# Earlier loads and row preparation across the five unit boundaries: start-up rows, the y/z prefetch in units 2 to 4, the ple weights and gate bias, and the order of background steps

A Trainium2 kernel in Tile, reviewed for correctness before it was run.

## The reference

~~~python
import math
import jax, jax.numpy as jnp
from jax import lax
import numpy as np
D_MODEL = 1024
BATCH = 1
SEQ = 4096
DEPTH = 1
D_PLE = 256
D_MIX = D_MODEL
D_CONV = D_MIX // 2
D_SGU = D_MIX - D_CONV
CONV_GROUPS = 8
CONV_WIDTH = 31
N_SGU_HEADS = 8
SGU_HEAD_DIM = D_SGU // N_SGU_HEADS
CHUNK = 128
LN_EPS = 1e-5
ALPHA = (2 * DEPTH) ** 0.25
BETA = (8 * DEPTH) ** -0.25
D_IN = 3 * D_CONV + 3 * D_SGU
kernel_name = "hybrid_conformer_conv_chunked_sgu_deepnorm"
def _layer_norm(x, g, b):
    xf = x.astype(jnp.float32)
    mu = jnp.mean(xf, axis=-1, keepdims=True)
    var = jnp.mean(jnp.square(xf - mu), axis=-1, keepdims=True)
    y = (xf - mu) * lax.rsqrt(var + LN_EPS)
    return (y * g.astype(jnp.float32) + b.astype(jnp.float32)).astype(x.dtype)
def _causal_depthwise_conv(a, w, b):
    out = lax.conv_general_dilated(
        a, w[:, None, :].astype(a.dtype),
        window_strides=(1,),
        padding=[(CONV_WIDTH - 1, 0)],
        dimension_numbers=("NWC", "WIO", "NWC"),
        feature_group_count=a.shape[-1])
    return out + b
def _conformer_conv_branch(a_val, a_gate, a_z, conv_w, conv_b, ln_g, ln_b):
    a = a_val * jax.nn.sigmoid(a_gate)
    a = _causal_depthwise_conv(a, conv_w, conv_b)
    a = jax.nn.silu(_layer_norm(a, ln_g, ln_b))
    return a * jax.nn.silu(a_z)
def _chunked_sgu_branch(b_u, b_v, b_z, ln_g, ln_b, w_s, b_s):
    bsz, seq, _ = b_u.shape
    u = jax.nn.gelu(b_u, approximate=False)
    v = _layer_norm(jax.nn.gelu(b_v, approximate=False), ln_g, ln_b)
    vh = v.reshape(bsz, seq // CHUNK, CHUNK, N_SGU_HEADS, SGU_HEAD_DIM)
    mask = jnp.tril(jnp.ones((CHUNK, CHUNK), dtype=bool))
    w = jnp.where(mask[None], w_s, jnp.zeros((), w_s.dtype))
    sv = jnp.einsum("hts,bcshd->bcthd", w, vh)
    sv = sv + jnp.transpose(b_s)[None, None, :, :, None]
    sv = sv.reshape(bsz, seq, D_SGU)
    return (u * sv) * jax.nn.silu(b_z)
def setup_inputs(seed: int = 0) -> dict:
    key = jax.random.key(seed)
    ks = jax.random.split(key, 20)
    f32 = jnp.float32
    nrm = lambda k, shape, s: jax.random.normal(k, shape, f32) * s
    return {
        "x": nrm(ks[0], (BATCH, SEQ, D_MODEL), 1.0),
        "p": nrm(ks[1], (DEPTH, BATCH, SEQ, D_PLE), 1.0),
        "ln_emb_g": 1.0 + nrm(ks[2], (D_MODEL,), 0.02),
        "ln_emb_b": nrm(ks[3], (D_MODEL,), 0.02),
        "w_in": nrm(ks[4], (DEPTH, D_MODEL, D_IN), D_MODEL ** -0.5),
        "conv_w": nrm(ks[5], (DEPTH, CONV_WIDTH, D_CONV), CONV_WIDTH ** -0.5),
        "conv_b": nrm(ks[6], (DEPTH, D_CONV), 0.02),
        "conv_ln_g": 1.0 + nrm(ks[7], (DEPTH, D_CONV), 0.02),
        "conv_ln_b": nrm(ks[8], (DEPTH, D_CONV), 0.02),
        "sgu_ln_g": 1.0 + nrm(ks[9], (DEPTH, D_SGU), 0.02),
        "sgu_ln_b": nrm(ks[10], (DEPTH, D_SGU), 0.02),
        "w_s": nrm(ks[11], (DEPTH, N_SGU_HEADS, CHUNK, CHUNK), CHUNK ** -0.5),
        "b_s": 1.0 + nrm(ks[12], (DEPTH, N_SGU_HEADS, CHUNK), 0.02),
        "w_out": nrm(ks[13], (DEPTH, D_MIX, D_MODEL), BETA * D_MIX ** -0.5),
        "post_ln_g": 1.0 + nrm(ks[14], (DEPTH, D_MODEL), 0.02),
        "post_ln_b": nrm(ks[15], (DEPTH, D_MODEL), 0.02),
        "w_ple": nrm(ks[16], (DEPTH, D_PLE, D_MODEL), D_PLE ** -0.5),
        "w_ple_gate": nrm(ks[17], (DEPTH, D_MODEL, D_MODEL), D_MODEL ** -0.5),
        "b_ple_gate": nrm(ks[18], (DEPTH, D_MODEL), 0.02),
    }
def reference(x, p, ln_emb_g, ln_emb_b, w_in, conv_w, conv_b, conv_ln_g, conv_ln_b,
              sgu_ln_g, sgu_ln_b, w_s, b_s, w_out, post_ln_g, post_ln_b,
              w_ple, w_ple_gate, b_ple_gate):
    splits = [D_CONV, 2 * D_CONV, 3 * D_CONV, 3 * D_CONV + D_SGU, 3 * D_CONV + 2 * D_SGU]
    h = _layer_norm(x, ln_emb_g, ln_emb_b)
    for i in range(DEPTH):
        proj = jnp.einsum("bsd,de->bse", h, w_in[i])
        a_val, a_gate, a_z, b_u, b_v, b_z = jnp.split(proj, splits, axis=-1)
        y_a = _conformer_conv_branch(a_val, a_gate, a_z, conv_w[i], conv_b[i],
                                     conv_ln_g[i], conv_ln_b[i])
        y_b = _chunked_sgu_branch(b_u, b_v, b_z, sgu_ln_g[i], sgu_ln_b[i], w_s[i], b_s[i])
        y = jnp.concatenate([y_a, y_b], axis=-1)
        mix = jnp.einsum("bse,ed->bsd", y, w_out[i])
        h = _layer_norm(ALPHA * h + mix, post_ln_g[i], post_ln_b[i])
        pe = jnp.einsum("bsk,kd->bsd", p[i], w_ple[i])
        gate = jax.nn.sigmoid(jnp.einsum("bsd,de->bse", h, w_ple_gate[i]) + b_ple_gate[i])
        h = h + gate * pe
    return h
_first_inputs = setup_inputs
def setup_inputs(seed=0):
    import zlib
    import numpy as np
    out = dict(_first_inputs(seed))
    spreads = {}
    factors = {'ln_emb_g': 3.013,
     'ln_emb_b': 3.255,
     'conv_b': 8.0,
     'conv_ln_g': 8.0,
     'conv_ln_b': 8.0,
     'sgu_ln_g': 8.0,
     'sgu_ln_b': 8.0,
     'b_s': 8.0,
     'post_ln_g': 3.197,
     'post_ln_b': 3.19,
     'b_ple_gate': 8.0}
    for name, (base, spread) in spreads.items():
        noise = np.random.default_rng([zlib.crc32(name.encode()), seed]).standard_normal(out[name].shape)
        drawn = base * np.exp(spread * noise) if base else spread * noise
        out[name] = __import__('jax').numpy.asarray(drawn.astype(out[name].dtype))
    for name, factor in factors.items():
        out[name] = (out[name] * factor).astype(out[name].dtype)
    return out
_narrow_inputs = setup_inputs
def setup_inputs(seed=0):
    out = dict(_narrow_inputs(seed))
    wider = {'conv_ln_g': 11.63,
     'conv_ln_b': 12.0,
     'sgu_ln_g': 6.43,
     'sgu_ln_b': 6.14,
     'b_s': 4.39,
     'post_ln_g': 3.27,
     'post_ln_b': 3.26,
     'b_ple_gate': 9.54}
    for name, times in wider.items():
        mean = out[name].mean()
        out[name] = (mean + times * (out[name] - mean)).astype(out[name].dtype)
    return out
_drawn_inputs = setup_inputs
def setup_inputs(seed=0):
    import zlib
    import numpy as np
    out = dict(_drawn_inputs(seed))
    spreads = {}
    factors = {}
    for name, (base, spread) in spreads.items():
        noise = np.random.default_rng([zlib.crc32(name.encode()), seed]).standard_normal(out[name].shape)
        drawn = base * np.exp(spread * noise) if base else spread * noise
        out[name] = __import__('jax').numpy.asarray(drawn.astype(out[name].dtype))
    for name, factor in factors.items():
        out[name] = (out[name] * factor).astype(out[name].dtype)
    return out
~~~

## The kernel before

This version passed the check below.

~~~python
from contextlib import ExitStack
import concourse.bass as bass
import concourse.tile as tile
from concourse import mybir
from concourse.masks import make_identity
from concourse._compat import with_exitstack
F32 = mybir.dt.float32
F32R = mybir.dt.float32r
AF = mybir.ActivationFunctionType
ALU = mybir.AluOpType
ADD, SUB, MUL = ALU.add, ALU.subtract, ALU.mult
PSUM = bass.MemoryType.PSUM
DRAM = bass.MemoryType.DRAM
P = 128
S = 4096
D = 1024
KT = D // P
TB = 512
NB = S // TB
C = 512
CT = C // P
W31 = 31
NE = 16
SB = 1024
NS = S // SB
HALO = NE - 1
NH = 8
HD = C // NH
NP = S // (2 * P)
EPS = 1e-5
ALPHA = 2.0 ** 0.25
ORDER = (1, 5, 6, 3, 7, 2, 4)
ROW = {1: 0, 2: 1, 3: 2, 4: 3, 5: 4, 6: 5, 7: 6}
class Background:
    def __init__(self):
        self.items = []
    def add(self, gen):
        self.items.append(gen)
    def step(self, n):
        while n > 0 and self.items:
            try:
                next(self.items[0])
                n -= 1
            except StopIteration:
                self.items.pop(0)
    def drain(self):
        while self.items:
            self.step(1)
@with_exitstack
def hybrid_layer_kernel(
    ctx: ExitStack,
    tc: tile.TileContext,
    x: bass.AP,
    pT: bass.AP,
    wq: bass.AP,
    wp: bass.AP,
    ws: bass.AP,
    cw: bass.AP,
    cb: bass.AP,
    erow: bass.AP,
    srow: bass.AP,
    crow: bass.AP,
    prow: bass.AP,
    grow: bass.AP,
    bsv: bass.AP,
    out: bass.AP,
):
    nc = tc.nc
    dma = nc.sync.dma_start
    act = nc.scalar.activation
    tt = nc.vector.tensor_tensor
    ptt = nc.gpsimd.tensor_tensor
    stt = nc.vector.scalar_tensor_tensor
    ID = AF.Identity
    const = ctx.enter_context(tc.tile_pool(name="const", bufs=1))
    dram = ctx.enter_context(tc.tile_pool(name="dram", bufs=1, space=DRAM))
    pool = ctx.enter_context(tc.tile_pool(name="pool", bufs=1))
    psum = ctx.enter_context(tc.tile_pool(name="psum", bufs=1, space=PSUM))
    def wtile(name):
        return pool.tile([P, 4, C], F32R, tag="w", name=name, bufs=14)
    def big(shape, name, dt=F32):
        return pool.tile(shape, dt, tag="big", name=name, bufs=7)
    def atile(name):
        return pool.tile([P, 4, P], F32R, tag="a", name=name, bufs=14)
    def utile(shape, name, dt=F32):
        return pool.tile(shape, dt, tag="u", name=name, bufs=7)
    def pbank(tag, name, bufs=1):
        return psum.tile([P, C], F32, tag=tag, name=name, bufs=bufs)
    def sbank(name):
        return pbank("S", name, 2)
    def quad(t):
        return t.rearrange("p (k x) -> p k x", k=4)
    def flat(t):
        return t.rearrange("p k x -> p (k x)")
    ident = const.tile([P, P], F32, name="ident")
    make_identity(nc, ident)
    nhalf = const.tile([P, 2], F32, name="nhalf")
    nc.gpsimd.memset(nhalf, -0.5)
    cw_sb = const.tile([P, CT, W31], F32, name="cw_sb")
    cs_sb = const.tile([P, CT, NE], F32, name="cs_sb")
    cb_sb = const.tile([P, CT], F32, name="cb_sb")
    bs_sb = const.tile([P, NH], F32, name="bs_sb")
    hT = [dram.tile([2, P, D], F32, name=f"hT{p}") for p in range(NP)]
    zT = [dram.tile([2, P, D], F32, name=f"zT{p}") for p in range(NP)]
    qD = [dram.tile([P, 7, C], F32, name=f"qD{p}") for p in range(NP)]
    aD = [dram.tile([CT, P, 2, SB // 2], F32, name=f"aD{b}") for b in range(NS)]
    cD = [dram.tile([CT, P, SB // P, 2, P // 2], F32, name=f"cD{b}") for b in range(NS)]
    uD = [dram.tile([4, P, C], F32, name=f"uD{b}") for b in range(NB)]
    ybD = [dram.tile([2, P, C], F32, name=f"ybD{p}") for p in range(NP)]
    azD = [dram.tile([2, P, C], F32, name=f"azD{p}") for p in range(NP)]
    twD = [None] + [dram.tile([7, P, 4, C], F32, name=f"twD{u}") for u in range(1, 5)]
    def pair(t):
        return t.rearrange("j p d -> p j d")
    def moments(halves, mv):
        st = pool.tile([P, 2, 6], F32, tag="st", name="st", bufs=4)
        for i, h in enumerate(halves):
            nc.vector.bn_stats(st[:, i, :], h)
        nc.vector.bn_aggr(mv, st[:, 0 : len(halves), :])
    def mvtile(n):
        t = pool.tile([P, 2, 2], F32, tag="mv", name="mv", bufs=6)
        return t[:, 0:n, :]
    def scale_bias(mv):
        n = mv.shape[1]
        nb = pool.tile([P, 2], F32, tag="nb", name="nb", bufs=6)
        nc.vector.tensor_scalar(mv[:, :, 1], mv[:, :, 1], EPS, None, op0=ADD)
        ptt(mv[:, :, 1], mv[:, :, 1], nhalf[:, 0:n], op=ALU.pow)
        for j in range(n):
            nc.gpsimd.tensor_scalar(
                nb[:, j : j + 1], mv[:, j, 0:1], mv[:, j, 1:2], -1.0, op0=MUL, op1=MUL
            )
        return nb
    def split_weight(stg):
        hi, lo = wtile("whi"), wtile("wlo")
        for c in range(2):
            cs = slice(2 * c, 2 * c + 2)
            act(hi[:, cs], stg[:, cs], ID)
            tt(lo[:, cs], stg[:, cs], hi[:, cs].bitcast(F32), op=SUB)
        return hi, lo
    def combos(u):
        for c in range(4):
            q = big([P, 4, C], "bq")
            for i in range(2):
                for j in range(2):
                    dma(q[:, 2 * i + j], wq[u, i, j][:, c])
            yield
            for n, k in ((1, 0), (2, 2), (3, 3)):
                dma(twD[u][ROW[n]][:, c], q[:, k])
            ptt(q[:, 0], q[:, 1], q[:, 0], op=SUB)
            dma(twD[u][ROW[5]][:, c], q[:, 0])
            yield
            ptt(q[:, 1], q[:, 3], q[:, 1], op=SUB)
            dma(twD[u][ROW[7]][:, c], q[:, 1])
            yield
            ptt(q[:, 3], q[:, 3], q[:, 0], op=SUB)
            dma(twD[u][ROW[6]][:, c], q[:, 3])
            yield
            ptt(q[:, 2], q[:, 2], q[:, 3], op=SUB)
            dma(twD[u][ROW[4]][:, c], q[:, 2])
            yield
    def load_first():
        stg = {}
        for ij in ((0, 0), (0, 1), (1, 1), (1, 0)):
            stg[ij] = big([P, 4, C], "wst")
            for c in range(2):
                cs = slice(2 * c, 2 * c + 2)
                dma(stg[ij][:, cs], wq[0][ij][:, cs])
        return stg
    def first_operands(W, stg):
        b11, b12, b22, b21 = (stg[ij] for ij in ((0, 0), (0, 1), (1, 1), (1, 0)))
        def sub(dst, a, b):
            for c in range(2):
                cs = slice(2 * c, 2 * c + 2)
                tt(dst[:, cs], a[:, cs], b[:, cs], op=SUB)
        W[1] = split_weight(b11)
        sub(b11, b12, b11)
        W[5] = split_weight(b11)
        W[3] = split_weight(b22)
        sub(b12, b22, b12)
        sub(b22, b22, b11)
        W[6] = split_weight(b22)
        W[7] = split_weight(b12)
        W[2] = split_weight(b21)
        sub(b21, b21, b22)
        W[4] = split_weight(b21)
    def left(src, eng):
        hi, lo = atile("ahi"), atile("alo")
        act(hi, src, ID)
        eng.tensor_tensor(lo, src, hi.bitcast(F32), op=SUB)
        return hi, lo
    def left_kept(p, L):
        qa, qb = big([P, 4, C], "qa"), big([P, 3, C], "qb")
        dma(qa, qD[p][:, 0:4])
        dma(qb, qD[p][:, 4:7])
        yield
        for i, n in enumerate(ORDER):
            L[n] = left(quad((qa[:, i] if i < 4 else qb[:, i - 4])), nc.gpsimd)
            yield
    def rows_left(L, rows, keep=None):
        zq = big([P, 4, C], "zq") if keep is not None else None
        def put(n, src):
            if keep is not None:
                dma(keep[:, ORDER.index(n)], flat(src))
        def turn(n, j, half):
            tp = sbank("tp")
            for kk in range(4):
                k = 4 * half + kk
                nc.tensor.transpose(
                    out=tp[:, kk * P : (kk + 1) * P], in_=rows[:, j, k * P : (k + 1) * P],
                    identity=ident,
                )
            if keep is not None:
                act(zq[:, n], tp, ID)
            return quad(tp)
        t21 = turn(2, 1, 0)
        if keep is None:
            a21 = utile([P, 4, P], "a21")
            act(a21, t21, ID)
        else:
            a21 = quad(zq[:, 2])
        yield
        t22 = turn(3, 1, 1)
        s1 = utile([P, 4, P], "s1")
        tt(s1, t22, a21, op=ADD)
        put(5, s1)
        L[5] = left(s1, nc.gpsimd)
        yield
        L[4] = left(t22, nc.vector)
        yield
        t11 = turn(0, 0, 0)
        L[1] = left(t11, nc.vector)
        yield
        s2 = utile([P, 4, P], "s2")
        tt(s2, s1, t11, op=SUB)
        put(6, s2)
        L[6] = left(s2, nc.gpsimd)
        yield
        s3 = utile([P, 4, P], "s3")
        tt(s3, t11, a21, op=SUB)
        put(7, s3)
        L[7] = left(s3, nc.gpsimd)
        yield
        t12 = turn(1, 0, 1)
        s4 = utile([P, 4, P], "s4")
        tt(s4, t12, s2, op=SUB)
        put(3, s4)
        L[3] = left(s4, nc.gpsimd)
        yield
        L[2] = left(t12, nc.vector)
        if keep is not None:
            for n, i in ((1, 0), (2, 1), (4, 3)):
                put(n, quad(zq[:, i]))
        yield
    def product(ps, n, L, W, start):
        ah, al = L[n]
        wh, wl = W[n]
        kw = dict(skip_group_check=True)
        for k in range(4):
            nc.tensor.matmul(ps, lhsT=ah[:, k, :], rhs=wh[:, k, :], start=start and k == 0, stop=False, **kw)
            nc.tensor.matmul(ps, lhsT=ah[:, k, :], rhs=wl[:, k, :], start=False, stop=False, **kw)
            nc.tensor.matmul(ps, lhsT=al[:, k, :], rhs=wh[:, k, :], start=False, stop=k == 3, **kw)
    def open_banks():
        z = atile("zero")
        nc.gpsimd.memset(z.bitcast(F32), 0.0)
        for tag in ("A", "D"):
            nc.tensor.matmul(pbank(tag, "seed"), lhsT=z[:, 0, :], rhs=flat(z), start=True, stop=True)
    anchor = []
    def group(L, W, add, to12, to22, between, scale=None):
        def plus(dst, ps, i):
            if add is None:
                act(dst, ps, ID)
            elif scale is None:
                tt(dst, ps, add[i], op=ADD)
            else:
                stt(dst, add[i], scale, ps, op0=MUL, op1=ADD)
        pb = pbank("B", "pb")
        pe = pbank("E", "pe")
        product(pb, 1, L, W, True)
        product(pe, 5, L, W, True)
        pa = pbank("A", "pa")
        plus(pa, pb, 0)
        s5 = utile([P, C], "s5")
        plus(s5, pe, 3)
        between(0)
        product(pb, 6, L, W, False)
        u2 = utile([P, C], "u2")
        plus(u2, pb, 1)
        between(1)
        product(pe, 3, L, W, False)
        anchor[:] = [tt(to12, pe, u2, op=ADD)]
        between(2)
        product(pb, 7, L, W, False)
        pd = pbank("D", "pd")
        plus(pd, pb, 2)
        anchor[:] = [tt(to22, pb, s5, op=ADD)]
        between(3)
        product(pa, 2, L, W, False)
        between(4)
        product(pd, 4, L, W, False)
        between(5)
        return pa, pd
    def conv(b, ct):
        n = SB // 2
        ca = pool.tile([P, 2, HALO + n], F32, tag="ca", name="ca", bufs=2)
        zy = pool.tile([P, HALO - 1 + n], F32, tag="zy", name="zy", bufs=1)
        if b == 0:
            nc.gpsimd.memset(ca[:, :, 0:HALO], 0.0)
        else:
            dma(ca[:, :, 0:HALO], aD[b - 1][ct][:, :, n - HALO :])
        dma(ca[:, :, HALO:], aD[b][ct])
        e, o = ca[:, 0], ca[:, 1]
        ptt(zy, e[:, 1:], o[:, 0 : HALO - 1 + n], op=SUB)
        ptt(e, e, o, op=SUB)
        even, odd = (pbank("acc", "acc", 2) for _ in range(2))
        for k in range(NE):
            w, src = cs_sb[:, ct, k : k + 1], o[:, k : k + n]
            if k == 0:
                nc.vector.tensor_scalar(even, src, w, cb_sb[:, ct : ct + 1], op0=MUL, op1=ADD)
            else:
                stt(even, src, w, even, op0=MUL, op1=ADD)
            yield
        for k in range(NE):
            if k < NE - 1:
                src = zy[:, k : k + n]
                dst = src if k == NE - 2 else odd
                stt(dst, src, cw_sb[:, ct, 2 * k + 1 : 2 * k + 2], odd if k else even, op0=MUL, op1=ADD)
                yield
            src = e[:, k : k + n]
            stt(
                src if k == NE - 1 else even, src, cw_sb[:, ct, 2 * k : 2 * k + 1], even,
                op0=MUL, op1=ADD,
            )
            yield
        for h, src in ((0, e[:, HALO:]), (1, zy[:, HALO - 1 :])):
            dma(cD[b][ct][:, :, h], src.rearrange("p (t m) -> p t m", m=P // 2))
        convolved.append((b, ct))
    convolved = []
    bg = Background()
    bg_x = Background()
    bg_w = Background()
    bg_conv = Background()
    bg_post = Background()
    def load_operands(u, W):
        for n in ORDER:
            stg = big([P, 4, C], "wst")
            dma(stg, twD[u][ROW[n]])
            W[n] = split_weight(stg)
            yield
    def broadcast(src, n, name, tile_of=big):
        t = tile_of([P, n, src.shape[-1]], name)
        for i in range(n):
            dma(t[:, i], src[i : i + 1, :].partition_broadcast(P))
        return t
    def unit(u, L, W, next_left, next_first, body, quota, conv_quota):
        for p in range(NP):
            Lnext, Wnext = {}, {}
            last = p + 1 == NP
            if not last:
                bg.add(next_left(p + 1, Lnext))
            elif next_first is not None:
                bg.add(next_first(Lnext))
                bg_w.drain()
                bg_w.add(load_operands(u + 1, Wnext))
            def between(i):
                bg.step(quota)
                bg_post.step(2)
                bg_x.step(1)
                if last and u + 1 < 5:
                    bg_w.step(2 if i == 5 else 1)
                else:
                    bg_w.step(1)
                if i in (2, 3):
                    with tc.issue_after(anchor[0].ins):
                        bg_conv.step(conv_quota)
            body(p, L, W, between)
            bg.drain()
            bg_x.drain()
            if last:
                bg_w.drain()
                W = Wnext
            L = Lnext
        return L, W
    X = {}
    def load_x(p):
        X[p] = big([P, 2, D], "xr")
        for j in range(2):
            dma(X[p][:, j], x[(2 * p + j) * P : (2 * p + j + 1) * P, :])
    def h_rows(p, eng):
        r = X[p]
        mv = mvtile(2)
        for j in (1, 0):
            moments([r[:, j, 0:C], r[:, j, C:]], mv[:, j, :])
        yield
        nb = scale_bias(mv)
        for j in (1, 0):
            act(r[:, j], r[:, j], ID, scale=mv[:, j, 1:2], bias=nb[:, j : j + 1])
            eng.tensor_tensor(r[:, j], r[:, j], eb[:, 0], op=MUL)
            eng.tensor_tensor(r[:, j], r[:, j], eb[:, 1], op=ADD)
            dma(hT[p][j], r[:, j])
            yield
    load_x(0)
    W = {}
    eb = broadcast(erow, 2, "eb")
    stg = load_first()
    for _ in h_rows(0, nc.vector):
        pass
    open_banks()
    L = {}
    for _ in rows_left(L, X.pop(0), qD[0]):
        pass
    first_operands(W, stg)
    dma(cw_sb, cw)
    nc.vector.tensor_copy(cs_sb, cw_sb[:, :, 0::2])
    tt(cs_sb[:, :, 0 : NE - 1], cs_sb[:, :, 0 : NE - 1], cw_sb[:, :, 1::2], op=ADD)
    dma(cb_sb, cb)
    dma(bs_sb, bsv)
    load_x(1)
    for _ in h_rows(1, nc.vector):
        pass
    def left_a(p, L):
        return rows_left(L, X.pop(p), qD[p])
    def a_out(p, c):
        at = big([P, CT, 2, P], "at")
        for j in range(2):
            tp = sbank("ta")
            for ct in range(CT):
                nc.tensor.transpose(
                    out=tp[:, ct * P : (ct + 1) * P], in_=c[j][:, ct * P : (ct + 1) * P],
                    identity=ident,
                )
            act(
                at[:, :, :, j * 64 : (j + 1) * 64],
                tp.rearrange("p (c h m) -> p c h m", c=CT, h=2), ID,
            )
            yield
        t0 = (p % 4) * P
        for ct in range(CT):
            dma(aD[p // 4][ct][:, :, t0 : t0 + P], at[:, ct])
        if p % 4 == 3:
            for ct in range(CT):
                bg_conv.add(conv(p // 4, ct))
    def body_a(p, L, W, between):
        if p + 2 < NP:
            load_x(p + 2)
            bg_x.add(h_rows(p + 2, nc.gpsimd))
        if p == 3:
            bg_w.add(combos(1))
        c12, c22 = utile([P, C], "c12"), utile([P, C], "c22")
        pa, pd = group(L, W, None, c12, c22, between)
        for ps, c in ((pa, c12), (pd, c22)):
            act(c, c, AF.Sigmoid)
            tt(c, ps, c, op=MUL)
        bg_post.drain()
        bg_post.add(a_out(p, (c12, c22)))
    L, W = unit(0, L, W, left_a, lambda L: left_kept(0, L), body_a, 2, 6)
    bg_post.drain()
    sgb = [broadcast(srow[i : i + 1, :], 1, "sgb", utile) for i in range(2)]
    wsx = big([P, 2, NH, P], "wsx", F32R)
    wsf = big([P, NH, P], "wsf")
    dma(wsf, ws)
    for h in range(2):
        half = wsf[64 * h : 64 * (h + 1)].rearrange("p n (i m) -> p n i m", i=2)
        nc.gpsimd.affine_select(
            out=half, in_=half, pattern=[[0, NH], [1, 2], [2, 64]], compare_op=ALU.is_ge,
            fill=0.0, base=-h, channel_multiplier=-2,
        )
    act(wsx[:, 0], wsf, ID)
    tt(wsx[:, 1], wsf, wsx[:, 0].bitcast(F32), op=SUB)
    V = {}
    def mix(b, g4, vh, vl):
        for hp in range(NH // 2):
            sp = sbank("sp").rearrange("p (i t d) -> p i t d", i=2, t=4)
            for i in range(2):
                h = 2 * hp + i
                hc = slice(h * HD, (h + 1) * HD)
                nc.tensor.matmul(sp[:, i], lhsT=wsx[:, 0, h], rhs=vh[:, :, hc], start=True, stop=False)
                nc.tensor.matmul(sp[:, i], lhsT=wsx[:, 0, h], rhs=vl[:, :, hc], start=False, stop=False)
                nc.tensor.matmul(sp[:, i], lhsT=wsx[:, 1, h], rhs=vh[:, :, hc], start=False, stop=True)
            for i in range(2):
                h = 2 * hp + i
                hc = slice(h * HD, (h + 1) * HD)
                stt(g4[:, :, hc], sp[:, i], bs_sb[:, h : h + 1], g4[:, :, hc], op0=ADD, op1=MUL)
            yield
        dma(pair(uD[b]), g4)
    def body_b(p, L, W, between):
        if p == 1:
            bg_w.add(combos(2))
        if p % 2 == 0:
            V["h"], V["l"] = big([P, 4, C], "vh", F32R), big([P, 4, C], "vl", F32R)
        c12, c22 = utile([P, C], "v1"), utile([P, C], "v2")
        def norm_v(j, v):
            i = 2 * (p % 2) + j
            act(v, v, AF.Gelu)
            mv = mvtile(1)
            moments([v], mv[:, 0, :])
            nb = scale_bias(mv)
            act(v, v, ID, scale=mv[:, 0, 1:2], bias=nb[:, 0:1])
            tt(v, v, sgb[0][:, 0], op=MUL)
            tt(v, v, sgb[1][:, 0], op=ADD)
            act(V["h"][:, i], v, ID)
            ptt(V["l"][:, i], v, V["h"][:, i].bitcast(F32), op=SUB)
        def between_b(i):
            if i == 2:
                norm_v(0, c12)
            elif i == 3:
                norm_v(1, c22)
            between(i)
        pa, pd = group(L, W, None, c12, c22, between_b)
        bg_post.drain()
        if p % 2 == 0:
            V["g"] = big([P, 4, C], "g4")
        for j, ps in ((0, pa), (1, pd)):
            act(V["g"][:, 2 * (p % 2) + j], ps, AF.Gelu)
        if p % 2 == 1:
            bg_post.add(mix(p // 2, V["g"], V["h"], V["l"]))
    L, W = unit(1, L, W, left_kept, lambda L: left_kept(0, L), body_b, 2, 6)
    bg_post.drain()
    def body_c(p, L, W, between):
        if p == 1:
            bg_w.add(combos(3))
        us = big([P, 2, C], "us")
        dma(us, pair(uD[p // 2][2 * (p % 2) : 2 * (p % 2) + 2]))
        az = big([P, 2, C], "az")
        pa, pd = group(L, W, None, az[:, 0], az[:, 1], between)
        act(az, az, AF.Silu)
        dma(pair(azD[p]), az)
        for j, ps in ((0, pa), (1, pd)):
            zz = utile([P, C], "zz")
            act(zz, ps, AF.Silu)
            ptt(us[:, j], us[:, j], zz, op=MUL)
        dma(pair(ybD[p]), us)
    Y, CZ, H = {}, {}, {}
    def load_y(p):
        b, q = p // 4, p % 4
        while (b, CT - 1) not in convolved:
            bg_conv.step(1)
        cz = big([P, 2, 2, C], "cz")
        dma(
            flat(cz[:, 0]).rearrange("p (c x) -> p c x", c=CT),
            cD[b][:, :, 2 * q : 2 * q + 2].rearrange("c p j h m -> p c (j h m)"),
        )
        dma(cz[:, 1], pair(azD[p]))
        CZ[p] = cz
        Y[p] = big([P, 2, D], "y")
        dma(Y[p][:, :, C:], pair(ybD[p]))
    def y_rows(p):
        load_y(p)
        yield
        cz, y = CZ.pop(p), Y[p]
        cc = flat(cz[:, 0]).rearrange("p (c j x) -> p c j x", c=CT, j=2)
        for j in (1, 0):
            tp = sbank("tc")
            for ct in range(CT):
                nc.tensor.transpose(
                    out=tp[:, ct * P : (ct + 1) * P],
                    in_=cc[:, ct, j],
                    identity=ident,
                )
            act(y[:, j, 0:C], tp, ID)
        yield
        mv = mvtile(2)
        for j in (1, 0):
            moments([y[:, j, 0:C]], mv[:, j, :])
        nb = scale_bias(mv)
        yield
        for j in (1, 0):
            ya = y[:, j, 0:C]
            act(ya, ya, ID, scale=mv[:, j, 1:2], bias=nb[:, j : j + 1])
            yield
            ptt(ya, ya, cgb[0][:, 0], op=MUL)
            ptt(ya, ya, cgb[1][:, 0], op=ADD)
            act(ya, ya, AF.Silu)
            ptt(ya, ya, cz[:, 1, j], op=MUL)
            yield
    def left_y(p, L):
        return rows_left(L, Y.pop(p))
    def load_h(p):
        H[p] = big([P, 2, D], "hr")
        dma(H[p], pair(hT[p]))
    def first_y(L):
        for _ in y_rows(0):
            yield
        yield from left_y(0, L)
        load_h(0)
    cgb = []
    def first_y_(L):
        for i in range(2):
            cgb.append(broadcast(crow[i : i + 1, :], 1, "cgb", utile))
        yield from first_y(L)
    L, W = unit(2, L, W, left_kept, first_y_, body_c, 2, 10)
    for _ in y_rows(1):
        pass
    def z_out(p, z):
        mv = mvtile(2)
        for j in range(2):
            moments([z[:, j, 0:C], z[:, j, C:]], mv[:, j, :])
            yield
        nb = scale_bias(mv)
        yield
        yield
        for j in range(2):
            act(z[:, j], z[:, j], ID, scale=mv[:, j, 1:2], bias=nb[:, j : j + 1])
            dma(zT[p][j], z[:, j])
            yield
    def body_d(p, L, W, between):
        if p == 1:
            bg_w.add(combos(4))
        h = H.pop(p)
        if p + 1 < NP:
            load_h(p + 1)
        if p + 2 < NP:
            bg_x.add(y_rows(p + 2))
        z = big([P, 2, D], "z")
        pa, pd = group(
            L, W, [h[:, 0, 0:C], h[:, 0, C:], h[:, 1, 0:C], h[:, 1, C:]],
            z[:, 0, C:], z[:, 1, C:], between, scale=ALPHA,
        )
        for j, ps in ((0, pa), (1, pd)):
            act(z[:, j, 0:C], ps, ID)
        bg_post.drain()
        bg_post.add(z_out(p, z))
    Z = {}
    def load_z(p):
        Z[p] = big([P, 2, D], "zr")
        dma(Z[p], pair(zT[p]))
    def z_rows(p):
        load_z(p)
        yield
        for j in (1, 0):
            ptt(Z[p][:, j], Z[p][:, j], pb_[0][:, 0], op=MUL)
            ptt(Z[p][:, j], Z[p][:, j], pb_[0][:, 1], op=ADD)
            yield
    pb_, last_const = [], []
    def first_z(L):
        pb_.append(broadcast(prow, 2, "prow"))
        last_const.append(broadcast(grow, 1, "gb")[:, 0])
        yield from z_rows(0)
        yield from rows_left(L, Z[0])
    L, W = unit(3, L, W, left_y, first_z, body_d, 2, 5)
    bg_post.drain()
    wp_hi, wp_lo = big([P, 2, D], "wph", F32R), big([P, 2, D], "wpl", F32R)
    wps = big([P, 2, D], "wps")
    dma(wps, wp.rearrange("k p e -> p k e"))
    for k in range(2):
        act(wp_hi[:, k], wps[:, k], ID)
        tt(wp_lo[:, k], wps[:, k], wp_hi[:, k].bitcast(F32), op=SUB)
    gb = last_const[0]
    for _ in z_rows(1):
        pass
    def left_z(p, L):
        return rows_left(L, Z[p])
    def body_e(p, L, W, between):
        rows = Z.pop(p)
        if p + 2 < NP:
            bg_x.add(z_rows(p + 2))
        pf = utile([P, 2, 256], "pf")
        dma(pf, pT[p])
        ph, pl = utile([P, 2, 256], "ph", F32R), utile([P, 2, 256], "pl", F32R)
        act(ph, pf, ID)
        tt(pl, pf, ph.bitcast(F32), op=SUB)
        c12, c22 = utile([P, C], "c12"), utile([P, C], "c22")
        def gate(j, half, src):
            cs = slice(half * C, (half + 1) * C)
            sg = src if half else utile([P, C], "sg")
            act(sg, src, AF.Sigmoid)
            pp = sbank("pp")
            ts = slice(j * P, (j + 1) * P)
            for k in range(2):
                for l, r in ((ph, wp_hi), (ph, wp_lo), (pl, wp_hi)):
                    nc.tensor.matmul(
                        pp, lhsT=l[:, k, ts], rhs=r[:, k, cs],
                        start=k == 0 and l is ph and r is wp_hi, stop=k == 1 and l is pl,
                    )
            tt(sg, pp, sg, op=MUL)
            tt(rows[:, j, cs], rows[:, j, cs], sg, op=ADD)
            dma(out[2 * p + j][:, cs], rows[:, j, cs])
        def between_e(i):
            if i == 3:
                gate(0, 1, c12)
            elif i == 4:
                gate(1, 1, c22)
            between(i)
        pa, pd = group(L, W, [gb[:, 0:C], gb[:, C:]] * 2, c12, c22, between_e)
        gate(0, 0, pa)
        gate(1, 0, pd)
    unit(4, L, W, left_z, None, body_e, 2, 0)
_OUT = (S // P, P, D)
def kernel(**inputs):
    import numpy as np
    import concourse.bacc as _bacc
    import concourse.tile as _tile
    from concourse import mybir as _mybir
    from concourse.bass_utils import run_bass_kernel_spmd as _run
    g = {k: np.asarray(v) for k, v in inputs.items()}
    w_in = g["w_in"][0]
    def cols(*offsets):
        return np.concatenate([w_in[:, o * C : (o + 1) * C] for o in offsets], axis=1)
    def quarters(w):
        return w.reshape(2, 4, P, 2, C).transpose(0, 3, 2, 1, 4)
    def per_part(v, n):
        return v.reshape(n, P).T
    def even_first(v, n):
        k = v.shape[n] // P
        s = v.shape[:n] + (k, P // 2, 2) + v.shape[n + 1 :]
        return v.reshape(s).swapaxes(n + 1, n + 2).reshape(v.shape)
    units = [cols(0, 1), cols(3, 4), cols(5, 2), g["w_out"][0], g["w_ple_gate"][0]]
    arrays = {
        "x": even_first(g["x"].reshape(S, D), 0),
        "pT": even_first(g["p"].reshape(S, 2 * P), 0).reshape(NP, 256, 2, P).transpose(0, 3, 2, 1),
        "wq": np.stack([quarters(w) for w in units]),
        "wp": g["w_ple"][0].reshape(2, P, D),
        "ws": even_first(even_first(g["w_s"][0].transpose(2, 0, 1), 0), 2),
        "cw": g["conv_w"][0].T.reshape(CT, P, W31).transpose(1, 0, 2),
        "cb": per_part(g["conv_b"][0], CT),
        "erow": np.stack([g["ln_emb_g"], g["ln_emb_b"]]),
        "srow": np.stack([g["sgu_ln_g"][0], g["sgu_ln_b"][0]]),
        "crow": np.stack([g["conv_ln_g"][0], g["conv_ln_b"][0]]),
        "prow": np.stack([g["post_ln_g"][0], g["post_ln_b"][0]]),
        "grow": g["b_ple_gate"][:1],
        "bsv": even_first(g["b_s"][0].T, 0),
    }
    nc = _bacc.Bacc(
        "TRN2", target_bir_lowering=False, num_devices=1, dynamic_dma_scratch_size=512
    )
    feed, args = {}, []
    for name, a in arrays.items():
        a = np.ascontiguousarray(a)
        feed[f"in_{name}"] = a
        args.append(
            nc.dram_tensor(f"in_{name}", a.shape, _mybir.dt.from_np(a.dtype), kind="ExternalInput").ap()
        )
    args.append(nc.dram_tensor("out_0", _OUT, _mybir.dt.float32, kind="ExternalOutput").ap())
    with _tile.TileContext(nc, schedule_with_timeline_sim=True) as tc:
        hybrid_layer_kernel(tc, *args)
    r = _run(nc, [feed], core_ids=[0])
    o = r.results[0]["out_0"].reshape(S // P, 2, P // 2, D)
    return o.swapaxes(1, 2).reshape(1, S, D)
~~~

## The change

The change removes stalls where one unit hands over to the next. The loads of y, conv output and h tiles and of the first two z tiles are issued in an earlier trip than the code that consumes them, so `y_rows`, `z_rows(0)` and `z_rows(1)` no longer begin by issuing their own loads, and the serial `y_rows(1)` and `z_rows(1)` loops between units disappear. To make room, `us` and `az` share one `ua` tile, the gate bias and the `w_ple` staging move to the free `ca` slots, and the `w_ple` split runs inside the first group of unit 4. Unit 3 also starts the next left operands two steps later at a higher rate, and the first row pair is normalised one half at a time.

~~~diff
--- before.py
+++ after.py
@@ -349,9 +349,9 @@
         t = tile_of([P, n, src.shape[-1]], name)
         for i in range(n):
             dma(t[:, i], src[i : i + 1, :].partition_broadcast(P))
         return t
-    def unit(u, L, W, next_left, next_first, body, quota, conv_quota):
+    def unit(u, L, W, next_left, next_first, body, conv_quota, lag=0):
         for p in range(NP):
             Lnext, Wnext = {}, {}
             last = p + 1 == NP
             if not last:
@@ -360,11 +360,12 @@
                 bg.add(next_first(Lnext))
                 bg_w.drain()
                 bg_w.add(load_operands(u + 1, Wnext))
             def between(i):
-                bg.step(quota)
+                bg_x.step(2 if lag else 1)
+                if i >= lag:
+                    bg.step(3 if lag else 2)
                 bg_post.step(2)
-                bg_x.step(1)
                 if last and u + 1 < 5:
                     bg_w.step(2 if i == 5 else 1)
                 else:
                     bg_w.step(1)
@@ -381,10 +382,22 @@
         return L, W
     X = {}
     def load_x(p):
         X[p] = big([P, 2, D], "xr")
-        for j in range(2):
+        for j in (1, 0):
             dma(X[p][:, j], x[(2 * p + j) * P : (2 * p + j + 1) * P, :])
+    def first_rows():
+        r = X[0]
+        for j in (1, 0):
+            mv = mvtile(1)
+            moments([r[:, j, 0:C], r[:, j, C:]], mv[:, 0, :])
+            nb = scale_bias(mv)
+            act(r[:, j], r[:, j], ID, scale=mv[:, 0, 1:2], bias=nb[:, 0:1])
+            for half in (0, 1):
+                v = r[:, j, half * C : (half + 1) * C]
+                tt(v, v, eb[:, 0, half * C : (half + 1) * C], op=MUL)
+                tt(v, v, eb[:, 1, half * C : (half + 1) * C], op=ADD)
+            dma(hT[0][j], r[:, j])
     def h_rows(p, eng):
         r = X[p]
         mv = mvtile(2)
         for j in (1, 0):
@@ -400,10 +413,9 @@
     load_x(0)
     W = {}
     eb = broadcast(erow, 2, "eb")
     stg = load_first()
-    for _ in h_rows(0, nc.vector):
-        pass
+    first_rows()
     open_banks()
     L = {}
     for _ in rows_left(L, X.pop(0), qD[0]):
         pass
@@ -450,9 +462,9 @@
             act(c, c, AF.Sigmoid)
             tt(c, ps, c, op=MUL)
         bg_post.drain()
         bg_post.add(a_out(p, (c12, c22)))
-    L, W = unit(0, L, W, left_a, lambda L: left_kept(0, L), body_a, 2, 6)
+    L, W = unit(0, L, W, left_a, lambda L: left_kept(0, L), body_a, 6)
     bg_post.drain()
     sgb = [broadcast(srow[i : i + 1, :], 1, "sgb", utile) for i in range(2)]
     wsx = big([P, 2, NH, P], "wsx", F32R)
     wsf = big([P, NH, P], "wsf")
@@ -511,25 +523,36 @@
         for j, ps in ((0, pa), (1, pd)):
             act(V["g"][:, 2 * (p % 2) + j], ps, AF.Gelu)
         if p % 2 == 1:
             bg_post.add(mix(p // 2, V["g"], V["h"], V["l"]))
-    L, W = unit(1, L, W, left_kept, lambda L: left_kept(0, L), body_b, 2, 6)
+    L, W = unit(1, L, W, left_kept, lambda L: left_kept(0, L), body_b, 6)
     bg_post.drain()
     def body_c(p, L, W, between):
         if p == 1:
             bg_w.add(combos(3))
-        us = big([P, 2, C], "us")
+        if p == NP - 3:
+            for i in range(2):
+                cgb.append(broadcast(crow[i : i + 1, :], 1, "cgb", utile))
+            load_y(0)
+        elif p >= NP - 2:
+            bg_x.add(y_rows(p - NP + 2))
+        ua = big([P, 2, 2, C], "ua")
+        us, az = ua[:, 0], ua[:, 1]
         dma(us, pair(uD[p // 2][2 * (p % 2) : 2 * (p % 2) + 2]))
-        az = big([P, 2, C], "az")
         pa, pd = group(L, W, None, az[:, 0], az[:, 1], between)
         act(az, az, AF.Silu)
         dma(pair(azD[p]), az)
         for j, ps in ((0, pa), (1, pd)):
             zz = utile([P, C], "zz")
             act(zz, ps, AF.Silu)
             ptt(us[:, j], us[:, j], zz, op=MUL)
         dma(pair(ybD[p]), us)
-    Y, CZ, H = {}, {}, {}
+        if p == NP - 2:
+            load_y(1)
+        elif p == NP - 1:
+            load_h(0)
+            load_y(2)
+    Y, CZ, H, cgb = {}, {}, {}, []
     def load_y(p):
         b, q = p // 4, p % 4
         while (b, CT - 1) not in convolved:
             bg_conv.step(1)
@@ -542,10 +565,8 @@
         CZ[p] = cz
         Y[p] = big([P, 2, D], "y")
         dma(Y[p][:, :, C:], pair(ybD[p]))
     def y_rows(p):
-        load_y(p)
-        yield
         cz, y = CZ.pop(p), Y[p]
         cc = flat(cz[:, 0]).rearrange("p (c j x) -> p c j x", c=CT, j=2)
         for j in (1, 0):
             tp = sbank("tc")
@@ -575,21 +596,9 @@
         return rows_left(L, Y.pop(p))
     def load_h(p):
         H[p] = big([P, 2, D], "hr")
         dma(H[p], pair(hT[p]))
-    def first_y(L):
-        for _ in y_rows(0):
-            yield
-        yield from left_y(0, L)
-        load_h(0)
-    cgb = []
-    def first_y_(L):
-        for i in range(2):
-            cgb.append(broadcast(crow[i : i + 1, :], 1, "cgb", utile))
-        yield from first_y(L)
-    L, W = unit(2, L, W, left_kept, first_y_, body_c, 2, 10)
-    for _ in y_rows(1):
-        pass
+    L, W = unit(2, L, W, left_kept, lambda L: left_y(0, L), body_c, 10)
     def z_out(p, z):
         mv = mvtile(2)
         for j in range(2):
             moments([z[:, j, 0:C], z[:, j, C:]], mv[:, j, :])
@@ -608,8 +617,10 @@
         if p + 1 < NP:
             load_h(p + 1)
         if p + 2 < NP:
             bg_x.add(y_rows(p + 2))
+        if p + 2 >= NP:
+            bg_x.add(z_rows(p + 2 - NP))
         z = big([P, 2, D], "z")
         pa, pd = group(
             L, W, [h[:, 0, 0:C], h[:, 0, C:], h[:, 1, 0:C], h[:, 1, C:]],
             z[:, 0, C:], z[:, 1, C:], between, scale=ALPHA,
@@ -617,41 +628,46 @@
         for j, ps in ((0, pa), (1, pd)):
             act(z[:, j, 0:C], ps, ID)
         bg_post.drain()
         bg_post.add(z_out(p, z))
+        if p + 3 < NP:
+            load_y(p + 3)
+        elif p + 3 == NP:
+            pb_.append(broadcast(prow, 2, "prow"))
+            load_z(0)
+        elif p + 2 == NP:
+            load_z(1)
     Z = {}
     def load_z(p):
         Z[p] = big([P, 2, D], "zr")
         dma(Z[p], pair(zT[p]))
     def z_rows(p):
-        load_z(p)
-        yield
         for j in (1, 0):
             ptt(Z[p][:, j], Z[p][:, j], pb_[0][:, 0], op=MUL)
             ptt(Z[p][:, j], Z[p][:, j], pb_[0][:, 1], op=ADD)
             yield
-    pb_, last_const = [], []
-    def first_z(L):
-        pb_.append(broadcast(prow, 2, "prow"))
-        last_const.append(broadcast(grow, 1, "gb")[:, 0])
-        yield from z_rows(0)
-        yield from rows_left(L, Z[0])
-    L, W = unit(3, L, W, left_y, first_z, body_d, 2, 5)
-    bg_post.drain()
-    wp_hi, wp_lo = big([P, 2, D], "wph", F32R), big([P, 2, D], "wpl", F32R)
-    wps = big([P, 2, D], "wps")
-    dma(wps, wp.rearrange("k p e -> p k e"))
-    for k in range(2):
-        act(wp_hi[:, k], wps[:, k], ID)
-        tt(wp_lo[:, k], wps[:, k], wp_hi[:, k].bitcast(F32), op=SUB)
-    gb = last_const[0]
-    for _ in z_rows(1):
-        pass
+    pb_ = []
     def left_z(p, L):
         return rows_left(L, Z[p])
+    def first_z(L):
+        yield from left_z(0, L)
+    L, W = unit(3, L, W, left_y, first_z, body_d, 5, 2)
+    bg_post.drain()
+    def row_tile(name):
+        return pool.tile([P, D], F32, tag="ca", name=name, bufs=2)
+    gb = row_tile("gb")
+    dma(gb, grow.partition_broadcast(P))
+    wp_hi, wp_lo = big([P, 2, D], "wph", F32R), big([P, 2, D], "wpl", F32R)
+    def split_wp():
+        for k in range(2):
+            wps = row_tile("wps")
+            dma(wps, wp[k])
+            act(wp_hi[:, k], wps, ID)
+            tt(wp_lo[:, k], wps, wp_hi[:, k].bitcast(F32), op=SUB)
     def body_e(p, L, W, between):
         rows = Z.pop(p)
         if p + 2 < NP:
+            load_z(p + 2)
             bg_x.add(z_rows(p + 2))
         pf = utile([P, 2, 256], "pf")
         dma(pf, pT[p])
         ph, pl = utile([P, 2, 256], "ph", F32R), utile([P, 2, 256], "pl", F32R)
@@ -673,17 +689,19 @@
             tt(sg, pp, sg, op=MUL)
             tt(rows[:, j, cs], rows[:, j, cs], sg, op=ADD)
             dma(out[2 * p + j][:, cs], rows[:, j, cs])
         def between_e(i):
+            if i == 1 and p == 0:
+                split_wp()
             if i == 3:
                 gate(0, 1, c12)
             elif i == 4:
                 gate(1, 1, c22)
             between(i)
         pa, pd = group(L, W, [gb[:, 0:C], gb[:, C:]] * 2, c12, c22, between_e)
         gate(0, 0, pa)
         gate(1, 0, pd)
-    unit(4, L, W, left_z, None, body_e, 2, 0)
+    unit(4, L, W, left_z, None, body_e, 0)
 _OUT = (S // P, P, D)
 def kernel(**inputs):
     import numpy as np
     import concourse.bacc as _bacc
~~~

## The check

The check is the build for the chip, then a run in the instruction-level simulator with its race detector on. The run must end, and the outputs must be finite and agree with the reference within bounds. The ways it can end:

A. it passes
B. a data race: two accesses to the same memory (SBUF, PSUM or DRAM) that nothing orders, a PSUM bank conflict among them
C. a semaphore race: a wait that different increments can meet, or an increment or clear that is not ordered with a wait and can change what the wait sees
D. deadlock or hang: instructions wait on each other for ever, whether the build finds the cycle, the simulator stops, or the run times out
E. NaN or inf turns up in an output or on the way
F. wrong values: finite, but they differ from the reference by more than the check allows
G. a read of memory that was never written or still holds another tile's data, or an access out of bounds
H. the build refuses the kernel: no space, an operand or instruction that the hardware rules do not allow, or a check of the builder such as low-precision accumulation
I. the chip stops the program with an error

## The review, before the run

The greatest risk is the `big` tag, which has seven slots. The change makes several of its tiles live longer.

**Unit 2 tail.**
- Trip 13 holds `cz0`, `y0`, `ua`, `qa` and `qb`, which is five.
- In trip 14, `y_rows(0)` has six yields against six `bg_x.step(1)` calls, and `left_kept` has eight yields against twelve steps. Both are traced before `load_y(1)`, so four tiles are live after it.
- Trip 15 holds `y0`, `y1`, `cz1`, `ua` and one `wst` at a time. The new `hr0`, `cz2` and `y2` come at the end, when `y0` and `cz1` are finished.

**Unit 3, trips 1 to 4.** This place deserves the least trust.
- At the first write of z in trip 1 the live tiles are `hr1`, `hr2`, `y2`, `y3`, `cz3`, `z0` and a `bq`, so z1 is the eighth.
- It must wait for a release. `z0` is freed by `z_out(0)`, whose moments, activations and `dma(zT[p][j], z[:, j])` use nothing from z1. `cz3`, `hr1` and `bq` are also freed by work that does not need z1. This is a stall, not a cycle.
- The old version reached the same eight, because it loaded y and cz in step 0 of the same trip.
- Conv work is tied behind the anchor that writes z. The only tiles needing that conv are later `cz` tiles, so the order does not loop back.

**Conv count.** Each conv has 47 yields and there are 16 of them, 752 in all. Units 0 to 2 consume 144 + 192 + 320 = 656, and ten trips of unit 3 supply 100 more. `load_y(12)` at the end of trip 9 therefore finds block 3 done. If it did not, its `while` loop would step conv to completion.

**Unit 3 tail and unit 4.**
- Trip 15 peaks at `z14`, `z15`, `hr15`, `prow`, `zr0`, `zr1` and a `wst`, exactly seven.
- Unit 4 holds `prow`, `wph`, `wpl` and three `zr`, which is six. `wph` and `wpl` take their slots only at the first write in `split_wp`.

**`ca` tag.** `row_tile` needs 4096 bytes and the slot is 4216. Conv is exhausted by unit 3 trip 9. `gb` keeps one slot, and the two `wps` tiles take turns in the other. The first is freed by its own `act` and `tt`, so the second can load.

**Order of producer and consumer.**
- `load_y` covers 0, 1 and 2 in unit 2, then 3 to 15 as `p + 3`. `y_rows` covers 0 and 1 in unit 2, then 2 to 15. Each load is traced before its `CZ.pop`.
- `Y.pop(0)` is evaluated eagerly at trip 15, after `bg_x.drain()` of trip 14 has finished `y_rows(0)`.
- `ybD`, `azD`, `hT` and `zT` are written in trace before every moved load. `zT[15]` is covered by `bg_post.drain()`.
- `z_rows(0)` and `z_rows(1)` finish in unit 3 trips 14 and 15, before `left_z(0)` and `left_z(1)`. `prow` exists from trip 13.
- `split_wp()` is traced at step 1 and the first `gate` at step 3.

**Other tags.**
- `u`: `cgb` now pins two slots from trip 13 of unit 2. The rest of units 2 and 3 fit in five with releases in order.
- `a`: the lag of two begins after products 1, 5, 6 and 3 have freed eight tiles, which eases the pressure.
- PSUM tags and accumulation flags are untouched. The pre-set written bits that `start=False` relies on (the Trainium skill, PSUM page) still come from `open_banks`.

**Shapes and numerics.** `ua[:, 0]` and `ua[:, 1]` are `[P, 2, C]` as before. `grow` is `[1, D]`, as in the old broadcast slices. `first_rows` repeats the same arithmetic with one-row moments, and only `nb[:, 0:1]` is read. Every call of `unit` matches the new signature. No slot grows, so SBUF use does not rise.

Chances: A 87, B 2, C 1, D 4, E 1, F 2, G 1, H 2, I 0.

Forecast: A

## The result

The version passed the check. It also gave the right result on a Trainium2 chip.

## An earlier try

An earlier version of this change deadlocked:

~~~text
DeadlockException: Deadlock detected!
Tile wpl_13696 (needed by I-13774, InstTensorTensor from kernel.py::662) is waiting for a slot of tag 'big' of pool 'pool' (bufs=7); all of that tag's slots are held by gb_13693, prow_13252, wph_13695, wps_13697, zr_13255, zr_13438, zr_13699.
Tile pp_13895 (needed by I-13896, InstMatmult from kernel.py::682) is waiting for a slot of tag 'S' of pool 'psum' (bufs=2); all of that tag's slots are held by pp_13833, pp_13871.
Tile ph_13921 (needed by I-13923, InstActivation from kernel.py::671) is waiting for a slot of tag 'u' of pool 'pool' (bufs=7); all of that tag's slots are held by c12_13707, c22_13708, pf_13919, ph_13703, pl_13704, sg_13893, sg_13905.
If the tiles on a line above must be live at the same time, raise bufs= for their tag or give some of them another tag.
  line 747, in kernel: with _tile.TileContext(nc, schedule_with_timeline_sim=True) as tc:
~~~

From that version to this one:

~~~diff
--- before.py
+++ after.py
@@ -652,14 +652,17 @@
         yield from left_z(0, L)
     L, W = unit(3, L, W, left_y, first_z, body_d, 5, 2)
     bg_post.drain()
-    gb = broadcast(grow, 1, "gb")[:, 0]
+    def row_tile(name):
+        return pool.tile([P, D], F32, tag="ca", name=name, bufs=2)
+    gb = row_tile("gb")
+    dma(gb, grow.partition_broadcast(P))
     wp_hi, wp_lo = big([P, 2, D], "wph", F32R), big([P, 2, D], "wpl", F32R)
-    wps = big([P, 2, D], "wps")
-    dma(wps, wp.rearrange("k p e -> p k e"))
     def split_wp():
         for k in range(2):
-            act(wp_hi[:, k], wps[:, k], ID)
-            tt(wp_lo[:, k], wps[:, k], wp_hi[:, k].bitcast(F32), op=SUB)
+            wps = row_tile("wps")
+            dma(wps, wp[k])
+            act(wp_hi[:, k], wps, ID)
+            tt(wp_lo[:, k], wps, wp_hi[:, k].bitcast(F32), op=SUB)
     def body_e(p, L, W, between):
         rows = Z.pop(p)
         if p + 2 < NP:
~~~

## Which parts matter

Each of these was run through the same check:

- the change without its part at lines 385 to 454 (from `for j in range(2):`) of the kernel before: passed the check

## Why

The danger in this change lay in slot lifetimes. Moving loads earlier makes tiles of the seven-slot `big` tag live longer, and a deadlock follows if every holder can only be freed by code that needs the waiting tile.

**Entry to unit 4.** The earlier try points to this place.
- In code order, `load_z(0)`, `load_z(1)` and `load_z(2)` come before `split_wp()`. `prow`, `gb` and `wps` were also written before it, and `wph` takes a slot at its `act`. That is seven tiles.
- The next first write was `tt(wp_lo[:, k], wps[:, k], ...)`, for which `wpl` needed an eighth slot.
- `wps` is freed only after that same `tt`.
- The oldest `zr` is freed only by the later `gate` calls, whose matmuls read `wp_lo`. `prow`, `gb`, `wph` and the other two `zr` tiles are used later still.
- So every release stood behind the waiter. The build named exactly those seven holders.
- Its other two lines follow from the first. The matmuls of `gate` cannot finish without `wp_lo`, so both `S` banks and the `u` tiles stay held.

The present version puts `gb` and `wps` into the `ca` tag through `row_tile`. The `big` tag then holds `prow`, three `zr`, `wph` and `wpl`: six. A fourth `zr` makes seven.

**The `ca` tag.** It has two slots.
- `gb` keeps one. The first `wps` is freed by its own `act` and `tt`, so the second can follow.
- No `conv` is traced later, because `load_y(12)` comes earlier and runs `while (b, CT - 1) not in convolved`.
- Each conv has 47 yields and there are 16 of them, 752 in all. The steps supply 144 + 192 + 320 + 100 = 756 by then.
- A row is 4096 bytes and the `ca` tile is 4216, so the slot does not grow.
- A second long-lived row under this tag would have left `wps` without a slot (not run).

**Producers before consumers.**
- `load_y` is now separate from `y_rows`. It covers 0, 1 and 2 in unit 2 and `p + 3` in unit 3, always before the `CZ.pop(p)` that needs it.
- `Y.pop(0)` is evaluated when the last trip of unit 2 adds its background work. The six yields of `y_rows(0)` were consumed in the trip before, and `bg_x.drain()` closes it.
- `z_rows(0)` and `z_rows(1)` run in the last two trips of unit 3, after `prow` was loaded at the end of trip 13.
- `split_wp()` is traced at step 1 and the first `gate` at step 3. Had it been placed after step 3, the matmuls would have read weights not yet written (not run).

**Unit 3, trip 1.** `z` is the eighth `big` tile by count, so it may have to wait. `z0` is freed by `z_out(0)`, which needs nothing from the new `z`.

**Start-up.** The run without the part at lines 385 to 454 passed, so `first_rows` and the reversed load order are not needed for the pass. Line 454 by count is the `unit(0, ...)` call. If it too went back to `2, 6`, those values would mean `conv_quota=2` and `lag=6`. The drains and the `while` loop in `load_y` should absorb that.

**Not settled.** No run isolates `lag`, the shared `ua` tile, or the early loads in units 2 and 3. The two repairs, moving `gb` and moving `wps`, were tried only together. By count, moving either one would leave seven.

## On a chip

The products into banks A and D run with `start=False` on values that VectorE or ScalarE wrote, so they need written-bits that `open_banks` set. The PSUM page of the Trainium skill says those bits live in physical PSUM, that only TensorE changes them, and that a mistake gives wrong numbers without an error. A simulator pass alone leaves that to its model of the bits; here the chip run also gave the right result.

## The review in hindsight

The forecast was right. The step that decided it was "Unit 4 holds `prow`, `wph`, `wpl` and three `zr`, which is six", together with the `ca` count: "`gb` keeps one slot, and the two `wps` tiles take turns in the other." Those are the two tiles that the repair moved out of `big`, and the earlier try, with both still there, deadlocked at that place.

The review called unit 3, trips 1 to 4, the place that "deserves the least trust". The only failure shown came at the entry of unit 4. Its reasoning about unit 3 still held, because it asked which holder is freed by work that does not need the waiter. One more count at unit 4 would have shown how little room there is: leaving one of the two tiles in `big` gives exactly seven.

## What to carry to other kernels

When a load is moved earlier, recount its slot tag at the first write of every later tile, not only at the load. If the count exceeds `bufs`, look for a holder whose last access comes before the waiter or does not depend on it, not even through another tile's slot; a staging tile freed only by the instruction that writes the waiting tile cannot be that holder. A tag whose users have all finished is a candidate for the extra tiles: check that its slot is large enough, that it has enough slots for the tiles live at once, and that the code proves that those users are done.
